# A change to a kernel

A Trainium2 kernel in raw Bass. Each change is traced through the code before it is run; then its result is given, and at the end why.

## The inputs

From the reference program:

~~~python
D_MODEL = 1024
BATCH = 1
SEQ = 2048
DEPTH = 1
MIX_WIDTH = D_MODEL
RET_WIDTH = MIX_WIDTH // 2
CONV_WIDTH = MIX_WIDTH - RET_WIDTH
RET_HEADS = 4
RET_HEAD_DIM = RET_WIDTH // RET_HEADS
CHUNK = 128
CONV_KERNEL = 31
MEM_LEN = 256
XATTN_HEADS = 4
XATTN_HEAD_DIM = D_MODEL // XATTN_HEADS
D_FF = 4 * D_MODEL
ROPE_THETA = 10000.0
EPS = 1e-6
IN_COLS = 4 * RET_WIDTH + 2 * CONV_WIDTH
kernel_name = "hybrid_retention_conformer_xattn_block"
_drawn_inputs = setup_inputs
def setup_inputs(seed: int = 0) -> dict:
    key = jax.random.key(seed)
    ks = jax.random.split(key, 24)
    f32 = jnp.float32
    def nrm(k, shape, scale):
        return jax.random.normal(k, shape, f32) * scale
    def gain(k, shape):
        return 1.0 + 0.05 * jax.random.normal(k, shape, f32)
    g0 = 1.0 - 2.0 ** (-5.0 - np.arange(RET_HEADS, dtype=np.float32))
    base_logit = jnp.asarray(np.log(g0) - np.log1p(-g0), f32)
    return {
        "x": jax.random.normal(ks[0], (BATCH, SEQ, D_MODEL), f32),
        "mem": jax.random.normal(ks[1], (BATCH, MEM_LEN, D_MODEL), f32),
        "positions": jnp.broadcast_to(jnp.arange(SEQ, dtype=jnp.int32), (BATCH, SEQ)),
        "mix_norm_w": gain(ks[2], (DEPTH, D_MODEL)),
        "w_in": nrm(ks[3], (DEPTH, D_MODEL, IN_COLS), D_MODEL ** -0.5),
        "ret_decay_f": base_logit[None] + 0.1 * jax.random.normal(ks[4], (DEPTH, RET_HEADS), f32),
        "ret_decay_b": base_logit[None] + 0.1 * jax.random.normal(ks[5], (DEPTH, RET_HEADS), f32),
        "ret_gn_w": gain(ks[6], (DEPTH, RET_WIDTH)),
        "ret_gn_b": nrm(ks[7], (DEPTH, RET_WIDTH), 0.02),
        "conv_w": nrm(ks[8], (DEPTH, CONV_KERNEL, 1, CONV_WIDTH), CONV_KERNEL ** -0.5),
        "conv_b": nrm(ks[9], (DEPTH, CONV_WIDTH), 0.02),
        "conv_ln_w": gain(ks[10], (DEPTH, CONV_WIDTH)),
        "conv_ln_b": nrm(ks[11], (DEPTH, CONV_WIDTH), 0.02),
        "w_out": nrm(ks[12], (DEPTH, MIX_WIDTH, D_MODEL), MIX_WIDTH ** -0.5),
        "xattn_norm_w": gain(ks[13], (DEPTH, D_MODEL)),
        "mem_norm_w": gain(ks[14], (DEPTH, D_MODEL)),
        "w_xq": nrm(ks[15], (DEPTH, D_MODEL, D_MODEL), D_MODEL ** -0.5),
        "w_xkv": nrm(ks[16], (DEPTH, D_MODEL, 2 * D_MODEL), D_MODEL ** -0.5),
        "w_xo": nrm(ks[17], (DEPTH, D_MODEL, D_MODEL), D_MODEL ** -0.5),
        "mlp_norm_w": gain(ks[18], (DEPTH, D_MODEL)),
        "w_ff1": nrm(ks[19], (DEPTH, D_MODEL, D_FF), D_MODEL ** -0.5),
        "w_ff2": nrm(ks[20], (DEPTH, D_FF, D_MODEL), D_FF ** -0.5),
        "final_norm_w": gain(ks[21], (D_MODEL,)),
    }
def setup_inputs(seed=0):
    import zlib
    import numpy as np
    out = dict(_drawn_inputs(seed))
    spreads = {}
    factors = {'ret_gn_w': 2.829,
     'ret_gn_b': 7.245,
     'conv_b': 3.812,
     'conv_ln_b': 6.903,
     'xattn_norm_w': 8.0,
     'mem_norm_w': 8.0,
     'mlp_norm_w': 6.601}
    for name, (base, spread) in spreads.items():
        noise = np.random.default_rng([zlib.crc32(name.encode()), seed]).standard_normal(out[name].shape)
        drawn = base * np.exp(spread * noise) if base else spread * noise
        out[name] = __import__('jax').numpy.asarray(drawn.astype(out[name].dtype))
    for name, factor in factors.items():
        out[name] = (out[name] * factor).astype(out[name].dtype)
    return out
~~~

## The kernel

This version passes the check below. Parts that the changes do not touch are left out, as marked.

~~~python
from contextlib import ExitStack
import numpy as np
import concourse.bass as bass
from concourse import mybir
F32 = mybir.dt.float32
F32R = mybir.dt.float32r
I32 = mybir.dt.int32
ALU = mybir.AluOpType
ACT = mybir.ActivationFunctionType
AX = mybir.AxisListType
P = 128
ROPE_THETA = 10000.0
# ... lines 13 to 15 left out
def build(nc, x, mem, positions, mix_norm_w, w_in, ret_decay_f, ret_decay_b, ret_gn_w, ret_gn_b,
          conv_w, conv_b, conv_ln_w, conv_ln_b, w_out, xattn_norm_w, mem_norm_w,
          w_xq, w_xkv, w_xo, mlp_norm_w, w_ff1, w_ff2, final_norm_w, rope_freq, out):
    S, D = x.shape[1], x.shape[2]
    M = mem.shape[1]
    KT = D // P
    NC = 512
    NS = S // NC
# ... lines 24 to 30 left out
    HEADS = ret_decay_f.shape[1]
# ... lines 32 to 39 left out
    assert HD == P and CT == HEADS == XH == NS == 4 and KT == 8 and NH == 2 and M == 2 * P and TAPS == 31
    G_MEM = NS * KT
    G_PROJ = G_MEM + KT
    PROJ = [("a", 16, 4), ("V", 0, 1), ("b", 20, 4), ("V", 1, 1), ("q", 0, 4), ("K", 0, 1),
            ("k", 4, 4), ("K", 1, 1), ("v", 8, 4), ("g", 12, 4)]
    GP = sum(b[2] for b in PROJ)
    BP = len(PROJ)
    CUM = [sum(b[2] for b in PROJ[:i]) for i in range(BP + 1)]
# ... lines 48 to 52 left out
    J_HALF0 = HEADS * BP
    J_XQ, J_XO, J_FF = KT, 2 * KT, 3 * KT
    J_PER_HALF = J_FF + FG * 2 * KT
    N_PER_HALF = KT + FG * KT
    H_XQ, H_XO, H_FF = 16, 32, 48
    H_PER_HALF = H_FF + FG * 16
# ... lines 59 to 63 left out
    k_d = nc.dram_tensor("k_d", [KT, P, 2, M], F32).ap()
    v_d = nc.dram_tensor("v_d", [KT, P, 2, M], F32).ap()
    tab_d = nc.dram_tensor("tab_d", [2, P, S], F32).ap()
    es = ExitStack()
    with es:
        def sem(name):
            return es.enter_context(nc.semaphore(name))
        def alloc(stack, name, shape, dt):
            return stack.enter_context(nc.sbuf_tensor(name, shape, dt))
# ... lines 73 to 91 left out
        with ExitStack() as s1:
            xhi = alloc(s1, "xhi", [P, KT, NS, NC], F32R)
            xlo = alloc(s1, "xlo", [P, KT, NS, NC], F32R)
            rs = alloc(s1, "rs", [P, NS, NC], F32)
            rsm = alloc(s1, "rsm", [P, M], F32)
            mhi = alloc(s1, "mhi", [P, KT, M], F32R)
            mlo = alloc(s1, "mlo", [P, KT, M], F32R)
# ... lines 99 to 105 left out
            kz = alloc(s1, "kz", [P, 4, M], F32)
            khl = alloc(s1, "khl", [P, 4, 2, M], F32R)
# ... lines 108 to 113 left out
        with ExitStack() as s2:
# ... lines 115 to 134 left out
            cv_r = b2("cv_r", (P, NC))
        with ExitStack() as s3:
# ... lines 137 to 145 left out
            kh = b3("kh", (P, 2, 2, M), F32R)
# ... lines 147 to 154 left out
            pr = b3("pr", (P, 2, 2, M))
            mx, nb, sm, ri = (b3(n, (P, 8)) for n in ("mx", "nb", "sm", "ri"))
            Y_ORDER = [4, 5, 6, 7, 0, 1, 2, 3]
# ... lines 158 to 163 left out
        w_hi = sem("w_hi")
        w_ready = sem("w_ready")
        mm_done = sem("mm_done")
        bank_free = sem("bank_free")
        x_in = [sem("x_in0"), sem("x_in1")]
# ... lines 169 to 189 left out
        block = es.enter_context(nc.Block())
# ... lines 191 to 194 left out
        p_qs, p_ks, p_qf = sem("p_qs"), sem("p_ks"), sem("p_qf")
# ... lines 196 to 203 left out
        c_in, c_me, c_cen, c_sq, c_va, c_std, c_rc, c_mul, c_aff, c_sig, c_out, c_st = (
            sem(n) for n in ("c_in", "c_me", "c_cen", "c_sq", "c_va", "c_std", "c_rc", "c_mul", "c_aff", "c_sig", "c_out", "c_st"))
# ... lines 206 to 208 left out
        hi_done, lo_done, z_up = sem("hi_done"), sem("lo_done"), sem("z_up")
        sq_done, ss_zero, ss_done = sem("sq_done"), sem("ss_zero"), sem("ss_done")
        n_mm, n_sq, n_rc = sem("n_mm"), sem("n_sq"), sem("n_rc")
        kv_in = sem("kv_in")
        sc_mm, mx_done, nb_done, p_exp, ri_done, p_nrm = (sem(n) for n in ("sc_mm", "mx_done", "nb_done", "p_exp", "ri_done", "p_nrm"))
        pt_mm, pt_hi, pt_lo, o_hi = (sem(n) for n in ("pt_mm", "pt_hi", "pt_lo", "o_hi"))
        zf, f_tr, f_cp = sem("zf"), sem("f_tr"), sem("f_cp")
        f_st = [sem("f_st0"), sem("f_st1")]
        @block.sync
        def _(sp):
            def load_weights(j, slot, src):
                sp.wait_ge(w_ready, j + 1)
                sp.dma_start(wraw[:, slot, :, :], src.rearrange("(k p) m -> p k m", p=P)).then_inc(w_full[slot], 16)
# ... lines 222 to 227 stand in the diff
            sp.dma_start(dec[:, 1, :], ret_decay_b[0:1, :].to_broadcast([P, HEADS])).then_inc(dec_in, 16)
            def proj_weights(c, b):
                kind, col, _ = PROJ[b]
                if kind == "K":
                    src = w_xkv[0, :, bass.ds((2 * c + col) * P, P)]
                elif kind == "V":
                    src = w_xkv[0, :, bass.ds((KT + 2 * c + col) * P, P)]
                else:
                    src = w_in[0, :, bass.ds((c + col) * P, P)]
                load_weights(BP * c + b, b % 2, src)
            proj_weights(0, 0)
# ... lines 239 to 243 left out
            for b in range(2, BP):
                proj_weights(0, b)
            with sp.Fori(1, HEADS) as c:
                for b in range(BP):
# ... lines 248 to 294 left out
            for h in range(HEADS):
# ... lines 296 to 305 left out
                if h + 1 == HEADS:
# ... lines 307 to 310 left out
                    for k in Y_ORDER[:KT - 1]:
# ... lines 312 to 320 left out
            k = Y_ORDER[KT - 1]
# ... lines 322 to 324 left out
            for h in range(2):
                J = J_HALF0 + J_PER_HALF * h
                with sp.Fori(1 - h, KT // 2) as i:
                    for s in range(2):
                        load_weights(J + 2 * i + s, s, w_out[0, :, bass.ds((2 * i + s) * P, P)])
                with sp.Fori(0, KT // 2) as i:
                    for s in range(2):
                        load_weights(J + J_XQ + 2 * i + s, s, w_xq[0, :, bass.ds((2 * i + s) * P, P)])
                with sp.Fori(0, KT // 2) as i:
                    for s in range(2):
                        load_weights(J + J_XO + 2 * i + s, s, w_xo[0, :, bass.ds((2 * i + s) * P, P)])
                with sp.Fori(0, FG) as g:
                    with sp.Fori(0, KT // 2) as i:
                        for s in range(2):
                            load_weights(J + J_FF + 16 * g + 2 * i + s, s,
                                         w_ff1[0, :, bass.ds((KT * g + 2 * i + s) * P, P)])
                    with sp.Fori(0, KT // 2) as i:
                        for s in range(2):
                            load_weights(J + J_FF + 16 * g + KT + 2 * i + s, s,
                                         w_ff2[0, bass.ds(g * D, D), bass.ds((2 * i + s) * P, P)])
        @block.gpsimd
        def _(pool):
# ... lines 347 to 357 left out
            pool.memset(junk[:, 2:3], 0.0).then_inc(w_ready, 2)
            pool.wait_ge(vec_ok, 2)
            def split_weights(j, full, slot, used, norm=None, count=None):
                pool.wait_ge(w_full[slot], full)
                if norm is not None:
                    pool.tensor_tensor(wraw[:, slot, :, :], wraw[:, slot, :, :],
                                       vec[:, norm:norm + KT].unsqueeze(2).to_broadcast([P, KT, P]),
                                       ALU.mult).then_inc(w_scaled, 1)
                    pool.wait_ge(w_scaled, count + 1)
                if used is not None:
                    wait_alone(pool, mm_done, used)
                pool.tensor_scalar(whi[:, slot, :, :], wraw[:, slot, :, :], 1.0, 0.0, ALU.mult, ALU.add).then_inc(w_hi, 1)
                pool.wait_ge(w_hi, j + 1)
                pool.tensor_tensor(wlo[:, slot, :, :], wraw[:, slot, :, :], whi[:, slot, :, :],
                                   ALU.subtract).then_inc(w_ready, 1)
            def proj_split(c, b):
                first = isinstance(c, int) and b < 2
                used = G_PROJ + GP * c + (CUM[b - 1] if b >= 2 else CUM[BP - 1 + b] - GP)
                split_weights(BP * c + b, 16 * (5 * c + b // 2) + 16, b % 2, None if first else used,
                              V_MEM if PROJ[b][0] in "KV" else V_MIX, BP * c + b)
            proj_split(0, 0)
            proj_split(0, 1)
            with pool.Fori(0, NS) as n:
                for k in range(KT):
# ... lines 382 to 384 left out
                    pool.tensor_tensor(xf[:, k % 4, :], xhi[:, k, n, :], xlo[:, k, n, :], ALU.add).then_inc(xf_done, 1)
            for b in range(2, BP):
                proj_split(0, b)
            with pool.Fori(1, HEADS) as c:
                for b in range(BP):
                    proj_split(c, b)
            leave_phase(pool)
            def swapped_k(h):
                pool.wait_ge(l_ks, 32 * h + 32)
                pool.tensor_tensor(ksb[:, :], ksb[:, :], sin_t[:, :], ALU.mult).then_inc(p_ks, 1)
            def swapped(h):
                swapped_k(h)
                pool.wait_ge(l_qs, 32 * h + 32)
                pool.tensor_tensor(qsb[:, :], qsb[:, :], sin_t[:, :], ALU.mult).then_inc(p_qs, 1)
            def decayed_q(h):
                pool.wait_ge(q_rot, h + 1)
                if not isinstance(h, int):
                    pool.wait_ge(y_mm, 4 * h)
                for dst, xi in ((q_f, xi_f), (q_b, xi_b)):
                    pool.tensor_tensor(dst[:, :].rearrange("p (c q) -> p c q", q=P),
                                       q_rot_b[:, :].rearrange("p (c q) -> p c q", q=P),
                                       xi[:, bass.ds(h, 1), :].to_broadcast([P, CH, P]), ALU.mult).then_inc(p_qf, 1)
            def silu(h):
                for i in range(4):
                    pool.wait_ge(sgd, 4 * h + i + 1)
                    pool.tensor_tensor(sg[:, i, :], gb[:, i * NC:(i + 1) * NC], sg[:, i, :], ALU.mult).then_inc(gate, 1)
            def gated(h):
                for i in range(4):
# ... lines 413 to 418 stand in the diff
            pool.wait_ge(l_tab, 32)
            swapped_k(0)
            pool.wait_ge(mm_done, G_HALF0)
            pool.wait_ge(bank_free, G_HALF0 + G0)
            pool.iota(io_t[:, 0, :], pattern=[[1, P]], base=0, channel_multiplier=-1,
                      allow_small_or_imprecise_dtypes=True).then_inc(iot, 1)
            pool.iota(io_s[:, 0, :], pattern=[[1, P]], base=1, channel_multiplier=0,
                      allow_small_or_imprecise_dtypes=True).then_inc(iot, 1)
            pool.iota(io_s[:, 1, :], pattern=[[-1, P]], base=P, channel_multiplier=0,
                      allow_small_or_imprecise_dtypes=True).then_inc(iot, 1)
            pool.iota(io_c[:, 0:1], pattern=[[1, 1]], base=P - 1, channel_multiplier=-1,
                      allow_small_or_imprecise_dtypes=True).then_inc(iot, 1)
            pool.iota(io_c[:, 1:2], pattern=[[1, 1]], base=0, channel_multiplier=1,
                      allow_small_or_imprecise_dtypes=True).then_inc(iot, 1)
            pool.wait_ge(l_qs, 32)
            pool.tensor_tensor(qsb[:, :], qsb[:, :], sin_t[:, :], ALU.mult).then_inc(p_qs, 1)
            pool.wait_ge(dec_act, 2 + 4 * HEADS)
            decayed_q(0)
# ... lines 437 to 448 stand in the diff
                G = G_HALF0 + G_PER_HALF * h
                N = J_HALF0 + N_PER_HALF * h
                L = 16 * (J_HALF0 // 2) + 16 * (J_PER_HALF // 2) * h + 16
                with pool.Fori(1 - h, KT // 2) as i:
                    for s in range(2):
                        split_weights(J + 2 * i + s, L + 16 * i, s, G + 4 * i + 2 * s - 2)
                for hh in range(XH):
                    for r in range(2):
                        used = G + (2 * (KT - 2 + r) + 2 if hh == 0 else G_XQ + 8 * (hh - 1) + 2 * r + 2)
                        split_weights(J + J_XQ + 2 * hh + r, L + 16 * (4 + hh), r, used, V_XN, N + 2 * hh + r)
                for s in range(2):
                    split_weights(J + J_XO + s, L + 16 * 8, s, G + G_XQ + 24 + 2 * s + 2)
                with pool.Fori(1, KT // 2) as i:
                    for s in range(2):
                        split_weights(J + J_XO + 2 * i + s, L + 16 * 8 + 16 * i, s, G + G_XO + 4 * i + 2 * s - 2)
                with pool.Fori(0, FG) as g:
                    with pool.Fori(0, KT // 2) as i:
                        for s in range(2):
                            split_weights(J + J_FF + 16 * g + 2 * i + s, L + 16 * 12 + 128 * g + 16 * i, s,
                                          G + G_FF + 32 * g + 4 * i + 2 * s - 2, V_MLP, N + KT + KT * g + 2 * i + s)
                    with pool.Fori(0, KT // 2) as i:
                        for s in range(2):
                            split_weights(J + J_FF + 16 * g + KT + 2 * i + s, L + 16 * 12 + 128 * g + 64 + 16 * i, s,
# ... lines 472 to 484 stand in the diff
                pe.wait_ge(bank_free, g + 1)
            pe.wait_ge(consts, 10)
            pe.wait_ge(vec_in, 16 * 11)
            pe.transpose(ps[:, 4, 0:60], vrow[0:60, :], ident[0:60, 0:60]).then_inc(vec_mm, 1)
            pe.transpose(ps[:, 5, 0:TAPS * CT], trow[0:TAPS * CT, :],
                         ident[0:TAPS * CT, 0:TAPS * CT]).then_inc(vec_mm, 1)
            with pe.Fori(0, NS) as n:
                for k in range(KT):
                    if k % 4 == 0:
                        pe.wait_ge(x_in[k // 4], 16 * n + 16)
                    bank_ready(KT * n + k)
# ... lines 496 to 500 left out
            for n in range(NS):
                pe.wait_ge(ssq_done, 2 + KT * (n + 1))
                pe.matmul(ps[:, 4 + n, :], mean_mat[:, :], rs[:, n, :], start=True, stop=True).then_inc(stat_mm, 1)
            pe.wait_ge(mem_in, 16)
            for k in range(KT):
                bank_ready(G_MEM + k)
                for t in range(2):
                    last = pe.transpose(ps[:, k % 4, t * P:(t + 1) * P], memt[:, t, k * P:(k + 1) * P], ident[:, :])
                last.then_inc(mm_done, 1)
            pe.wait_ge(ssq_done, 2 + KT * (NS + 1))
            pe.wait_ge(stat_sq, 1)
            pe.matmul(ps[:, 4, 0:M], mean_mat[:, :], rsm[:, :], start=True, stop=True).then_inc(stat_mm, 1)
# ... lines 513 to 526 stand in the diff
                        pe.wait_ge(kv_lo, 4 * c)
                        for t in range(2):
                            last = pe.transpose(ps[:, 6 + r, t * P:(t + 1) * P], kz[:, r, t * P:(t + 1) * P], ident[:, :])
                        last.then_inc(vt_mm0, 1)
            leave_phase(pe)
            def key_tokens(h):
                pe.wait_ge(k_rot, h + 1)
                for i in range(4):
                    for c in range(4):
                        cc = 4 * i + c
                        last = pe.transpose(ps[:, 4 + i, c * P:(c + 1) * P], k_rot_b[:, cc * P:(cc + 1) * P], ident[:, :])
# ... lines 538 to 546 left out
            def core(h):
                pe.wait_ge(v2, 2 * h + 1)
                if not isinstance(h, int) or h:
                    pe.wait_ge(std, h)
                    pe.wait_ge(c_std, h)
                for i in range(4):
                    for c in range(4):
                        cc = 4 * i + c
                        last = pe.matmul(ps[:, i, c * P:(c + 1) * P], k_tok[:, cc, :], v_f[:, cc, :], start=True, stop=True)
                    last.then_inc(kvf_mm, 1)
                pe.wait_ge(v2, 2 * h + 2)
                if not isinstance(h, int) or h:
                    pe.wait_ge(y_mul, 4 * h)
                for i in reversed(range(4)):
                    for c in range(4):
                        cc = 4 * i + c
                        last = pe.matmul(ps[:, 4 + i, c * P:(c + 1) * P], k_tok[:, cc, :], v_b[:, cc, :], start=True, stop=True)
                    last.then_inc(kvb_mm, 1)
                pe.wait_ge(q_rot, h + 1)
                pe.wait_ge(f_scan, 15 * h + 15)
                for i in range(4):
                    for c in range(4):
                        cc = 4 * i + c
                        last = pe.matmul(ps[:, i, c * P:(c + 1) * P], k_rot_b[:, cc * P:(cc + 1) * P],
                                         q_rot_b[:, cc * P:(cc + 1) * P], start=True, stop=True)
                    last.then_inc(s_mm, 1)
                pe.wait_ge(b_scan, 15 * h + 15)
                pe.wait_ge(p_qf, 2 * h + 2)
                for i in range(4):
                    pe.wait_ge(s_ev, 4 * h + i + 1)
                    for c in range(4):
                        cc = 4 * i + c
                        o = ps[:, 4 + i, c * P:(c + 1) * P]
                        pe.matmul(o, v_tok[:, cc, :], sT[:, cc, :], start=True, stop=False)
                        pe.matmul(o, st_f[:, cc, :], q_f[:, cc * P:(cc + 1) * P], start=False, stop=False)
                        last = pe.matmul(o, st_b[:, cc, :], q_b[:, cc * P:(cc + 1) * P], start=False, stop=True)
                    last.then_inc(y_mm, 1)
                for i in range(4):
                    pe.wait_ge(y_ev, 4 * h + i + 1)
                    pe.matmul(ps[:, i, :], mean_mat[:, :], y_b[:, i, :], start=True, stop=True).then_inc(me_mm, 1)
# ... lines 587 to 604 left out
            with pe.Fori(0, HEADS - 1) as h:
                core(h)
# ... lines 607 to 611 left out
            core(HEADS - 1)
            norms(HEADS - 1)
            spread(HEADS - 1)
            leave_phase(pe)
            def stats(h, count, first):
                pe.wait_ge(ss_done, 2 + count)
                if first is not None:
                    first()
                for n in range(NH):
                    pe.matmul(ps[:, 4 + n, :], mean_mat[:, :], ssq[:, n, :], start=True, stop=True).then_inc(n_mm, 1)
            for h in range(2):
                G = G_HALF0 + G_PER_HALF * h
                J = J_HALF0 + J_PER_HALF * h
# ... lines 625 to 635 stand in the diff
                    pe.wait_ge(ysp_lo, KT * h + Y_ORDER.index(k) + 1)
                if h == 0:
                    mix(0, ready=split_done)
                with pe.Fori(1, KT // 2) as i:
                    mix(i)
# ... lines 641 to 651 stand in the diff
                        n = u // 2
                        pe.wait_ge(lo_done, H + H_XQ + 4 * hh + 3 + n)
                        pe.wait_ge(p_exp, 2 * U + 2 * u + 2)
                        for t in range(2):
                            o = ps[:, 4 + u % 2, t * M:(t + 1) * M]
                            tt = 2 * (u % 2) + t
                            for r in range(2):
                                a, b = (q[:, 6 + r, n, tt * P:(tt + 1) * P] for q in (ahi, alo))
                                pe.matmul(o, a, kh[:, r, 0, :], start=(r == 0), stop=False)
                                pe.matmul(o, a, kh[:, r, 1, :], start=False, stop=False)
                                last = pe.matmul(o, b, kh[:, r, 0, :], start=False, stop=(r == 1))
# ... lines 663 to 671 left out
                    def outputs(n):
                        pe.wait_ge(pt_lo, U + 2 * n + 4)
                        for d in range(2):
                            bank_ready(G + G_XQ + 8 * hh + 4 + 2 * n + d)
# ... lines 676 to 692 left out
                with pe.Fori(0, KT // 2) as i:
                    product(i, G + G_XO, J + J_XO, ahi, alo, lambda k: released(pe, G + G_XQ + 8 * (k // 2) + 6 + k % 2))
                stats(h, Q_PER_HALF * h + 32, lambda: pe.wait_ge(p_exp, 32 * h + 32 + 4))
                with pe.Fori(0, FG) as g:
                    with pe.Fori(0, KT // 2) as i:
                        product(i, G + G_FF + 32 * g, J + J_FF + 16 * g, bhi, blo,
                                lambda k: pe.wait_ge(lo_done, H + H_XO + 2 * k + 2))
                    with pe.Fori(0, KT // 2) as i:
                        product(i, G + G_FF + 32 * g + 16, J + J_FF + 16 * g + KT, ahi, alo,
                                lambda k: pe.wait_ge(lo_done, H + H_FF + 16 * g + 2 * k + 2))
                stats(h, Q_PER_HALF * h + 48, lambda: pe.wait_ge(n_sq, 6 * h + 4))
                if h == 0:
                    mix(0, 1, lambda k: pe.wait_ge(ysp_lo, KT + Y_ORDER.index(k) + 1))
# ... lines 706 to 717 left out
        @block.scalar
        def _(act):
# ... lines 720 to 734 left out
            for n in range(NS):
                for k in range(KT):
                    g = KT * n + k
                    act.wait_ge(mm_done, g + 1)
                    if k % 4 == 3 and n + 1 < NS:
                        s = k // 4
                        act.dma_start(xt[:, s, :, :], xr[n + 1, :, :, s * (D // 2):(s + 1) * (D // 2)]).then_inc(x_in[s], 16)
                    act.activation(xhi[:, k, n, :], ps[:, k % 4, :], ACT.Copy).then_inc(hi0, 1)
# ... lines 743 to 747 left out
            for k in range(KT):
                g = G_MEM + k
                act.wait_ge(mm_done, g + 1)
                act.activation(mhi[:, k, :], ps[:, k % 4, 0:M], ACT.Copy).then_inc(hi0, 1)
                act.wait_ge(ssq_done, g + 1)
                act.activation(sq0[:, k % 2, 0:M], ps[:, k % 4, 0:M], ACT.Square).then_inc(sq0_done, 1)
            act.wait_ge(stat_mm, NS + 1)
            act.activation(rsm[:, :], ps[:, 4, 0:M], ACT.Sqrt, bias=eps[:, :], scale=P / D).then_inc(stat_sq, 1)
            with act.Fori(0, HEADS) as c:
# ... lines 757 to 763 left out
                def high(b, slot):
                    act.wait_ge(kv_st[slot], 16 * c)
                    if slot < 2:
                        act.wait_ge(vt_mm0, 2 * c + slot + 1)
                        act.activation(khl[:, slot, 0, :], ps[:, 6 + slot, 0:M], ACT.Copy).then_inc(kv_hi, 1)
                    else:
                        last_of(b)
                        act.activation(khl[:, slot, 0, :], kz[:, slot, :], ACT.Copy).then_inc(kv_hi, 1)
                def store_kv(slot, order):
                    act.wait_ge(kv_lo, 4 * c + order + 1)
                    dst = (v_d if slot < 2 else k_d)[2 * c + slot % 2]
                    act.dma_start(dst, khl[:, slot, :, :].bitcast(F32)).then_inc(kv_st[slot], 16)
# ... lines 776 to 827 left out
            def spreads(h):
# ... lines 829 to 842 left out
                act.activation(cv_r[:, :], ps[:, 2, :], ACT.Sqrt, bias=eps[:, :], scale=P / CW).then_inc(c_std, 1)
# ... lines 844 to 872 left out
            split_high(0, Y_ORDER[:KT - 1])
# ... lines 874 to 876 left out
            split_high(0, Y_ORDER[KT - 1:])
            leave_phase(act)
            act.wait_ge(phase, 5 * 2)
            for h in range(2):
                G = G_HALF0 + G_PER_HALF * h
                H = H_PER_HALF * h
# ... lines 883 to 895 left out
                with act.Fori(h, KT // 2) as i:
                    residual(i, G, H, Q)
                norm_sqrt(0)
                with act.Fori(0, XH) as hh:
                    U = 16 * h + 4 * hh
                    act.wait_ge(mm_done, G + G_XQ + 8 * hh)
                    act.dma_start(kh[:, :, :, :].bitcast(F32), k_d[bass.ds(2 * hh, 2)].rearrange("r p a m -> p r a m")).then_inc(kv_in, 16)
                    act.dma_start(vh[:, :, :, :, :].rearrange("p d a m k -> p d a (m k)").bitcast(F32),
                                  v_d[bass.ds(2 * hh, 2)].rearrange("r p a m -> p r a m")).then_inc(kv_in, 16)
                    for r in range(2):
                        for n in range(NH):
                            e = 4 * hh + 2 * r + n
                            released(act, G + G_XQ + 8 * hh + 2 * r + n)
                            act.activation(ahi[:, 6 + r, n, :], z[:, n, :], ACT.Copy).then_inc(hi_done, 1)
                    def o_high(n):
                        for d in range(2):
                            act.wait_ge(mm_done, G + G_XQ + 8 * hh + 4 + 2 * n + d + 1)
                            act.activation(ahi[:, 2 * hh + d, n, :], ps[:, 2 * n + d, :], ACT.Copy).then_inc(o_hi, 1)
                    def exponents(u):
                        act.wait_ge(nb_done, U + u + 1)
                        for t in range(2):
                            c = 2 * u + t
                            act.activation(pr[:, u % 2, t, :], ps[:, 4 + u % 2, t * M:(t + 1) * M], ACT.Exp, bias=nb[:, c:c + 1],
                                           scale=XSCALE, accum_out=sm[:, c:c + 1]).then_inc(p_exp, 1)
                    def probs_high(u):
                        act.wait_ge(pt_mm, U + u + 1)
                        act.activation(pth[:, :, (u % 2) * M:(u % 2 + 1) * M],
# ... lines 923 to 925 left out
                    if h:
                        for slot in range(2):
                            act.wait_ge(f_st[slot], 64)
# ... lines 929 to 936 left out
                with act.Fori(0, KT // 2) as i:
                    residual(i, G + G_XO, H + H_XO, Q + 16)
# ... lines 939 to 949 left out
                if h == 0:
                    act.wait_ge(mm_done, G + G_FF + 32 * (FG - 1) + 16)
                    for k in Y_ORDER:
# ... lines 953 to 960 left out
                if h == 0:
                    act.wait_ge(mm_done, G + G_PER_HALF)
                    split_high(1, Y_ORDER)
# ... lines 964 to 983 left out
        @block.vector
        def _(dve):
# ... lines 986 to 998 left out
            step(dve.reciprocal(lg[:, 5], lg[:, 2]), 5)
# ... lines 1000 to 1008 left out
            with dve.Fori(0, NS) as n:
                for k in range(KT):
                    g = KT * n + k
                    dve.wait_ge(sq0_done, g + 1)
                    dve.tensor_tensor(xlo[:, k, n, :], ps[:, k % 4, :], xhi[:, k, n, :], ALU.subtract).then_inc(bank_free, 1)
                    dve.wait_ge(ssq_done, g + 2)
                    dve.tensor_tensor(rs[:, n, :], rs[:, n, :], sq0[:, k % 2, :], ALU.add).then_inc(ssq_done, 1)
            for n in range(NS - 1):
                dve.wait_ge(stat_sq, n + 1)
                dve.reciprocal(rs[:, n, :], rs[:, n, :]).then_inc(stat_rc, 1)
            for k in range(KT):
                g = G_MEM + k
                dve.wait_ge(sq0_done, g + 1)
                dve.tensor_tensor(mlo[:, k, :], ps[:, k % 4, 0:M], mhi[:, k, :], ALU.subtract).then_inc(bank_free, 1)
                dve.wait_ge(ssq_done, g + 2)
                dve.tensor_tensor(rsm[:, :], rsm[:, :], sq0[:, k % 2, 0:M], ALU.add).then_inc(ssq_done, 1)
            dve.wait_ge(stat_sq, NS)
            dve.reciprocal(rs[:, NS - 1, :], rs[:, NS - 1, :]).then_inc(stat_rc, 1)
            dve.wait_ge(stat_sq, NS + 1)
            dve.reciprocal(rsm[:, :], rsm[:, :]).then_inc(stat_rc, 1)
# ... lines 1029 to 1031 left out
            with dve.Fori(0, HEADS) as c:
# ... lines 1033 to 1037 left out
                def evac_kv(b, slot):
                    g = CUM[b]
                    dve.wait_ge(mm_done, G + g + 1)
                    dve.tensor_tensor(kz[:, slot, :], ps[:, g % 4, 0:M], rsm[:, :], ALU.mult).then_inc(bank_free, 1)
                def low(slot, order):
                    dve.wait_ge(kv_hi, 4 * c + order + 1)
                    src = ps[:, 6 + slot, 0:M] if slot < 2 else kz[:, slot, :]
                    dve.tensor_tensor(khl[:, slot, 1, :], src, khl[:, slot, 0, :], ALU.subtract).then_inc(kv_lo, 1)
                def tap(t):
                    src = upad[:, t:t + S]
                    dve.wait_ge(conv_step, TAPS * c + t)
                    if t == 0:
                        dve.wait_ge(acc_st, 16 * c)
                        for slot in range(4):
                            dve.wait_ge(xf_st[slot], 16 * NS * KT // 4)
# ... lines 1053 to 1118 left out
            def rotate_k(h):
                dve.wait_ge(l_k, 16 * h + 16)
                dve.tensor_tensor(kb_[:, :], kb_[:, :], cos_t[:, :], ALU.mult).then_inc(r_k, 1)
                dve.wait_ge(r_k, h + 1)
                dve.wait_ge(p_ks, h + 1)
                dve.tensor_tensor(k_rot_b[:, :], kb_[:, :], ksb[:, :], ALU.add).then_inc(k_rot, 1)
            def rotate_q(h):
                dve.wait_ge(l_q, 16 * h + 16)
                dve.tensor_tensor(qb_[:, :], qb_[:, :], cos_t[:, :], ALU.mult).then_inc(r_q, 1)
                dve.wait_ge(r_q, h + 1)
                dve.wait_ge(p_qs, h + 1)
                dve.tensor_tensor(q_rot_b[:, :], qb_[:, :], qsb[:, :], ALU.add).then_inc(q_rot, 1)
            def weighted_values(h):
                dve.wait_ge(vt_ev, 4 * h + 4)
                if not isinstance(h, int):
                    dve.wait_ge(kvb_mm, 4 * h)
                dve.tensor_scalar(v_f[:, :, :], v_tok[:, :, :], zeta[:, 0, bass.ds(h, 1)], None, ALU.mult).then_inc(v2, 1)
                dve.tensor_scalar(v_b[:, :, :], v_tok[:, :, :], zeta[:, 1, bass.ds(h, 1)], None, ALU.mult).then_inc(v2, 1)
            def core(h):
                dve.wait_ge(y_mm, 4 * h)
                for c in range(CH - 1):
                    if c % 4 == 0:
                        dve.wait_ge(kvf_mm, 4 * h + c // 4 + 1)
                    dve.wait_ge(f_scan, 15 * h + c)
                    dve.scalar_tensor_tensor(out=st_f[:, c + 1, :], in0=st_f[:, c, :], scalar=gch[:, 0, bass.ds(h, 1)],
                                             in1=ps[:, c // 4, (c % 4) * P:(c % 4 + 1) * P],
                                             op0=ALU.mult, op1=ALU.add).then_inc(f_scan, 1)
                for m in range(CH - 1):
                    c = CH - 1 - m
                    if m % 4 == 0:
                        dve.wait_ge(kvb_mm, 4 * h + m // 4 + 1)
                    dve.wait_ge(b_scan, 15 * h + m)
                    dve.scalar_tensor_tensor(out=st_b[:, c - 1, :], in0=st_b[:, c, :], scalar=gch[:, 1, bass.ds(h, 1)],
                                             in1=ps[:, 4 + c // 4, (c % 4) * P:(c % 4 + 1) * P],
                                             op0=ALU.mult, op1=ALU.add).then_inc(b_scan, 1)
                for i in range(4):
# ... lines 1155 to 1161 stand in the diff
                dve.wait_ge(c_me, h + 1)
                for c in range(CT):
                    dve.scalar_tensor_tensor(out=cv[:, c, :], in0=ps[:, 1, :], scalar=-float(P) / CW, in1=cv[:, c, :],
                                             op0=ALU.mult, op1=ALU.add).then_inc(c_cen, 1)
                if between is not None:
# ... lines 1167 to 1174 stand in the diff
                for i in range(4):
# ... lines 1176 to 1183 stand in the diff
                for c in range(CT):
                    dve.wait_ge(c_mul, CT * h + c + 1)
                    dve.tensor_scalar(cv[:, c, :], cv[:, c, :], vec[:, V_LNW + c:V_LNW + c + 1], vec[:, V_LNB + c:V_LNB + c + 1],
                                      ALU.mult, ALU.add).then_inc(c_aff, 1)
            def split_low(h, tiles):
                for k in tiles:
                    dve.wait_ge(ysp_hi, KT * h + Y_ORDER.index(k) + 1)
                    dve.tensor_tensor(alo[:, k, :, :], y_stage[:, k, :, :], ahi[:, k, :, :], ALU.subtract).then_inc(ysp_lo, 1)
            dve.wait_ge(l_tab, 32)
            rotate_k(0)
            decay_masks()
            dve.memset(st_f[:, 0, :], 0.0).then_inc(zero_st, 1)
            dve.memset(st_b[:, CH - 1, :], 0.0).then_inc(zero_st, 1)
            rotate_q(0)
            weighted_values(0)
# ... lines 1199 to 1213 stand in the diff
            dve.memset(junk[:, 4:5], 0.0).then_inc(ss_done, 2)
            dve.memset(junk[:, 5:6], 0.0).then_inc(pt_lo, 2)
            for h in range(2):
                G = G_HALF0 + G_PER_HALF * h
                H = H_PER_HALF * h
                Q = Q_PER_HALF * h
                def residual(i, g, hb, qb):
                    for s in range(2):
                        for n in range(NH):
                            e = 4 * i + 2 * s + n
                            m = 2 * i + s
# ... lines 1225 to 1227 left out
                            dve.tensor_tensor(blo[:, m, n, :], res[:, m, n, :], bhi[:, m, n, :], ALU.subtract).then_inc(lo_done, 1)
# ... lines 1229 to 1231 left out
                def norm_recip(count):
                    for n in range(NH):
                        dve.wait_ge(n_sq, 6 * h + count + n + 1)
                        dve.reciprocal(rstd[:, n, :], rstd[:, n, :]).then_inc(n_rc, 1)
# ... lines 1236 to 1245 left out
                with dve.Fori(h, KT // 2) as i:
                    residual(i, G, H, Q)
                norm_recip(0)
                zero_sums(1)
                with dve.Fori(0, XH) as hh:
                    U = 16 * h + 4 * hh
                    for r in range(2):
                        for n in range(NH):
                            e = 2 * r + n
                            dve.wait_ge(mm_done, G + G_XQ + 8 * hh + e + 1)
                            dve.tensor_tensor(z[:, n, :], ps[:, e, :], rstd[:, n, :], ALU.mult).then_inc(bank_free, 1)
                            dve.wait_ge(hi_done, H + H_XQ + 4 * hh + e + 1)
                            dve.tensor_tensor(alo[:, 6 + r, n, :], z[:, n, :], ahi[:, 6 + r, n, :], ALU.subtract).then_inc(lo_done, 1)
# ... lines 1259 to 1264 left out
                    def normalise(u):
                        dve.wait_ge(p_exp, 2 * U + 2 * u + 6)
                        dve.reciprocal(ri[:, 2 * u:2 * u + 2], sm[:, 2 * u:2 * u + 2]).then_inc(ri_done, 1)
# ... lines 1268 to 1271 left out
                    def probs_low(u):
                        cols = slice((u % 2) * M, (u % 2 + 1) * M)
# ... lines 1274 to 1276 left out
                    def o_low(n):
                        for d in range(2):
                            dve.wait_ge(o_hi, 16 * h + 4 * hh + 2 * n + d + 1)
                            dve.tensor_tensor(alo[:, 2 * hh + d, n, :], ps[:, 2 * n + d, :], ahi[:, 2 * hh + d, n, :],
# ... lines 1281 to 1295 left out
                with dve.Fori(0, KT // 2) as i:
                    residual(i, G + G_XO, H + H_XO, Q + 16)
                norm_recip(2)
                zero_sums(2)
                def hidden(g):
                    with dve.Fori(0, KT // 2) as i:
                        for s in range(2):
                            for n in range(NH):
# ... lines 1304 to 1310 left out
                                dve.wait_ge(hi_done, H + H_FF + 16 * g + e + 1)
                                dve.tensor_tensor(alo[:, 2 * i + s, n, :], z[:, n, :], ahi[:, 2 * i + s, n, :],
                                                  ALU.subtract).then_inc(lo_done, 1)
# ... lines 1314 to 1331 left out
                if h == 0:
                    split_low(1, Y_ORDER)
# ... lines 1334 to 1362 left out
~~~

## The check

Each version is built for the chip and then run in the instruction-level simulator with its race detector on. The run must end, and the outputs must be finite and agree with the reference within bounds. A version can fail by a data race, a semaphore race, a deadlock, NaN or inf, wrong values, a read of memory that it has not written, or a refusal by the build. The simulator fills memory that was never written with NaN and refuses most reads of bytes that still belong to an earlier tile.

## Change 1, to the kernel above

~~~diff
--- before.py
+++ after.py
@@ -222,6 +222,7 @@
             xr = x.rearrange("b (n s p) d -> n p (b s) d", s=4, p=P)
             for s in range(2):
                 sp.dma_start(xt[:, s, :, :], xr[0, :, :, s * (D // 2):(s + 1) * (D // 2)]).then_inc(x_in[s], 16)
+            sp.wait_ge(x_in[0], 16)
             sp.dma_start(memt[:, :, :], mem.rearrange("b (s p) d -> p (b s) d", p=P)).then_inc(mem_in, 16)
             sp.dma_start(freq[:, :], rope_freq).then_inc(tab_in, 16)
             sp.dma_start(dec[:, 0, :], ret_decay_f[0:1, :].to_broadcast([P, HEADS])).then_inc(dec_in, 16)
@@ -413,6 +414,7 @@
                     pool.wait_ge(gate, 4 * h + i + 1)
                     pool.wait_ge(y_aff, 4 * h + i + 1)
                     pool.tensor_tensor(y_b[:, i, :], y_b[:, i, :], sg[:, i, :], ALU.mult).then_inc(y_out, 1)
+            def conv_silu(h):
                 for c in range(CT):
                     pool.wait_ge(c_sig, CT * h + c + 1)
                     pool.tensor_tensor(cv[:, c, :], cv[:, c, :], cv_w[:, c % 2, :], ALU.mult).then_inc(c_out, 1)
@@ -437,12 +439,19 @@
             silu(0)
             for s in range(2):
                 split_weights(J_HALF0 + s, 16 * (J_HALF0 // 2) + 16, s, G_HALF0)
-            with pool.Fori(0, HEADS - 1) as h:
-                swapped(h + 1)
+            swapped(1)
+            with pool.Fori(0, HEADS - 2) as h:
                 decayed_q(h + 1)
                 gated(h)
+                swapped(h + 2)
+                conv_silu(h)
                 silu(h + 1)
+            decayed_q(HEADS - 1)
+            gated(HEADS - 2)
+            conv_silu(HEADS - 2)
+            silu(HEADS - 1)
             gated(HEADS - 1)
+            conv_silu(HEADS - 1)
             leave_phase(pool)
             for h in range(2):
                 J = J_HALF0 + J_PER_HALF * h
@@ -472,13 +481,18 @@
                                           G + G_FF + 32 * g + 16 + 4 * i + 2 * s - 2)
         @block.tensor
         def _(pe):
-            def gemm(bank, slot, hi, lo, n, before=None, order=range(KT)):
+            def gemm(bank, slot, hi, lo, n, before=None, order=range(KT), block=None):
                 o = ps[:, bank, 0:n]
+                if block is not None:
+                    pe.wait_ge(w_hi, block + 1)
                 for k in order:
                     if before is not None:
                         before(k)
                     nc.tensor.matmul(o, whi[:, slot, k, :], hi(k), start=(k == order[0]), stop=False)
                     nc.tensor.matmul(o, whi[:, slot, k, :], lo(k), start=False, stop=False)
+                if block is not None:
+                    pe.wait_ge(w_ready, block + 3)
+                for k in order:
                     last = nc.tensor.matmul(o, wlo[:, slot, k, :], hi(k), start=False, stop=(k == order[-1]))
                 last.then_inc(mm_done, 1)
             def bank_ready(g):
@@ -513,14 +527,14 @@
             released(pe, G_PROJ - 1)
             with pe.Fori(0, HEADS) as c:
                 for b, (kind, col, groups) in enumerate(PROJ):
-                    pe.wait_ge(w_ready, BP * c + b + 3)
                     for n in range(groups):
                         g = CUM[b] + n
                         bank_ready(G_PROJ + GP * c + g)
+                        fresh = BP * c + b if n == 0 else None
                         if kind in "KV":
-                            gemm(g % 4, b % 2, lambda k: mhi[:, k, :], lambda k: mlo[:, k, :], M)
+                            gemm(g % 4, b % 2, lambda k: mhi[:, k, :], lambda k: mlo[:, k, :], M, block=fresh)
                         else:
-                            gemm(g % 4, b % 2, lambda k, n=n: xhi[:, k, n, :], lambda k, n=n: xlo[:, k, n, :], NC)
+                            gemm(g % 4, b % 2, lambda k, n=n: xhi[:, k, n, :], lambda k, n=n: xlo[:, k, n, :], NC, block=fresh)
                     if b >= 2 and PROJ[b - 1][0] == "V":
                         r = PROJ[b - 1][1]
                         released(pe, G_PROJ + GP * c + CUM[b - 1])
@@ -625,11 +639,10 @@
                 H = H_PER_HALF * h
                 def product(i, g, j, hi, lo, ready, order=range(KT)):
                     for s in range(2):
-                        pe.wait_ge(w_ready, j + 2 * i + s + 3)
                         for n in range(NH):
                             bank_ready(g + 4 * i + 2 * s + n)
                             gemm(2 * s + n, s, lambda k: hi[:, k, n, :], lambda k: lo[:, k, n, :], NC,
-                                 ready if s == 0 and n == 0 else None, order)
+                                 ready if s == 0 and n == 0 else None, order, j + 2 * i + s if n == 0 else None)
                 def mix(i, h=h, ready=None):
                     product(i, G_HALF0 + G_PER_HALF * h, J_HALF0 + J_PER_HALF * h, ahi, alo, ready, Y_ORDER)
                 def split_done(k, h=h):
@@ -641,11 +654,11 @@
                 stats(h, Q_PER_HALF * h + 16, (lambda: pe.wait_ge(f_cp, 16 * h)) if h else None)
                 with pe.Fori(0, XH) as hh:
                     for r in range(2):
-                        pe.wait_ge(w_ready, J + J_XQ + 2 * hh + r + 3)
                         for n in range(NH):
                             bank_ready(G + G_XQ + 8 * hh + 2 * r + n)
                             gemm(2 * r + n, r, lambda k: bhi[:, k, n, :], lambda k: blo[:, k, n, :], NC,
-                                 (lambda k: pe.wait_ge(lo_done, H + 2 * k + 2)) if r == n == 0 else None)
+                                 (lambda k: pe.wait_ge(lo_done, H + 2 * k + 2)) if r == n == 0 else None,
+                                 block=J + J_XQ + 2 * hh + r if n == 0 else None)
                     U = 16 * h + 4 * hh
                     pe.wait_ge(kv_in, 128 * h + 32 * hh + 32)
                     def scores(u):
@@ -1155,7 +1168,7 @@
                     dve.wait_ge(s_mm, 4 * h + i + 1)
                     dve.tensor_tensor(sT[:, 4 * i:4 * i + 4, :], ps[:, i, :].rearrange("p (c q) -> p c q", c=4),
                                       dmask[:, h, :].unsqueeze(1).to_broadcast([P, 4, P]), ALU.mult).then_inc(s_ev, 1)
-            def norm(h, between=None, late=None):
+            def norm(h, between=None):
                 for i in range(4):
                     dve.wait_ge(me_mm, 4 * h + i + 1)
                     dve.tensor_tensor(y_b[:, i, :], y_b[:, i, :], ps[:, i, :], ALU.subtract).then_inc(cen, 1)
@@ -1167,8 +1180,6 @@
                     between()
                 dve.wait_ge(std, h + 1)
                 dve.reciprocal(rec[:, :], rec[:, :]).then_inc(rc, 1)
-                dve.wait_ge(c_std, h + 1)
-                dve.reciprocal(cv_r[:, :], cv_r[:, :]).then_inc(c_rc, 1)
                 for i in range(4):
                     dve.wait_ge(bc_mm, 4 * h + i + 1)
                     dve.tensor_tensor(y_b[:, i, :], y_b[:, i, :], ps[:, 4 + i, :], ALU.mult).then_inc(y_mul, 1)
@@ -1176,8 +1187,9 @@
                     dve.wait_ge(y_mul, 4 * h + i + 1)
                     dve.tensor_scalar(y_b[:, i, :], y_b[:, i, :], vec[:, bass.ds(V_GNW + h, 1)], vec[:, bass.ds(V_GNB + h, 1)],
                                       ALU.mult, ALU.add).then_inc(y_aff, 1)
-                if late is not None:
-                    late()
+            def conv_norm(h):
+                dve.wait_ge(c_std, h + 1)
+                dve.reciprocal(cv_r[:, :], cv_r[:, :]).then_inc(c_rc, 1)
                 dve.wait_ge(c_rc, h + 1)
                 for c in range(CT):
                     dve.tensor_tensor(cv[:, c, :], cv[:, c, :], cv_r[:, :], ALU.mult).then_inc(c_mul, 1)
@@ -1199,15 +1211,24 @@
             dve.wait_ge(dec_act, 2 + 4 * HEADS + 2)
             step(dve.tensor_scalar(dmask[:, :, :], dmask[:, :, :], KSCALE, None, ALU.mult), 12 + HEADS)
             dve.wait_ge(zero_st, 2)
-            with dve.Fori(0, HEADS - 1) as h:
-                core(h)
+            def next_rotation(h):
                 dve.wait_ge(s_mm, 4 * h + 4)
                 dve.wait_ge(p_qf, 2 * h + 2)
                 rotate_k(h + 1)
                 rotate_q(h + 1)
+            core(0)
+            next_rotation(0)
+            norm(0, lambda: weighted_values(1))
+            with dve.Fori(1, HEADS - 1) as h:
+                core(h)
+                conv_norm(h - 1)
+                next_rotation(h)
                 norm(h, lambda: weighted_values(h + 1))
             core(HEADS - 1)
-            norm(HEADS - 1, late=lambda: split_low(0, Y_ORDER[:KT - 1]))
+            conv_norm(HEADS - 2)
+            norm(HEADS - 1)
+            split_low(0, Y_ORDER[:KT - 1])
+            conv_norm(HEADS - 1)
             split_low(0, Y_ORDER[KT - 1:])
             leave_phase(dve)
             dve.wait_ge(phase, 5 * 2)
~~~

### Trace

1. Hunks in order.
 - sync: a wait `x_in[0] >= 16` before the `memt` load.
 - gpsimd: `gated` loses its conv loop, now `conv_silu` (`cv`, `cv_w`, `c_sig`, `c_out`).
 - gpsimd loop: `swapped(1)` is hoisted, the loop runs over 0 to 1 with `swapped(h + 2)`, and heads 2 and 3 are peeled, with `decayed_q(HEADS - 1)` called on a Python integer (`q_f`, `q_b`, `p_qf`).
 - tensor: `gemm` waits on `w_hi` for the `whi` products and on `w_ready` for the `wlo` products. Three call sites drop their `w_ready` wait and pass `block`.
 - vector: `norm` loses its conv tail and `late`, and `conv_norm` is new (`cv_r`, `cv`, `c_rc`, `c_mul`, `c_aff`).
 - vector loop: head 0 is peeled, and `conv_norm(h - 1)` follows `core(h)`. At the end `split_low` stands between `norm(3)` and `conv_norm(3)`.

2. The sync wait. The first load increments `x_in[0]` by 16. The scalar engine's next load into it comes after `mm_done` of k = 3, and the PE waits `x_in[0] >= 16` before that group. The second increment therefore cannot supply the first 16, and the wait always ends.

3. `gemm` and its counts. For block j, gpsimd does `whi ... then_inc(w_hi, 1)`, waits `w_hi >= j + 1`, then writes `wlo` with `then_inc(w_ready, 1)`. `w_ready` starts with 2, so block j complete means j + 3.
 - Block 0: hi products wait for `w_hi` 1, lo products for `w_ready` 3. Block 39: 40 and 42. Both match.
 - Could gpsimd overwrite `whi` early? The `used` wait on `mm_done` precedes it and is unchanged; `mm_done` is raised by the last `wlo` matmul of a group.
 - Gpsimd reading `whi` while the PE reads it is two reads.

4. Accumulation order in `gemm`. The first matmul is `start=(k == order[0])` in the first loop; the last is `stop=(k == order[-1])` in the second. The group stays in one bank and no other group opens in between, so the sum is the same set of 24 products. The positional call in `product` is `before, order, block`, matching the signature. Groups with n > 0 pass None and follow n = 0 of the same block on the PE queue. The PE may now hold a bank while waiting for `w_ready`, but `split_weights` waits only for the load, `w_scaled` and older `mm_done`, so no cycle forms.

5. Vector, head 0 peeled. `norm(0, lambda: weighted_values(1))` passes the integer 1, and `weighted_values` has `if not isinstance(h, int): dve.wait_ge(kvb_mm, 4 * h)`. The wait for `kvb_mm >= 4` is therefore skipped before `v_f` and `v_b` are rewritten. Is the PE finished reading head 0's values? In `core(0)`, c = 12 waits `kvf_mm >= 4` and m = 12 waits `kvb_mm >= 4` on the same queue. Those two waits close it.

6. Vector, delayed conv. Does `core(1)` need something produced only after `conv_norm(0)`? From the other engines it needs `y_mm`, `kvf_mm`, `kvb_mm` and `s_mm`. Up to `s_mm`, the PE's `core(1)` waits `v2 >= 3` and `v2 >= 4`, `std >= 1`, `c_std >= 1`, `y_mul >= 4`, `q_rot >= 2` and the forward scan. The vector engine supplies its share in `norm(0)` and `next_rotation(0)`, and the scan in `core(1)` itself; `std` and `c_std` do not need `c_aff`. The scalar engine's full order is left out. `cv_r` for head 1 needs `c_va`, which follows `c_cen` of head 1, issued after `conv_norm(0)` whose affine waited for `c_mul`. No fault in the printed lines.

7. Vector tail. `split_low` on seven tiles already preceded the `cv_r` multiplies through `late`; only the reciprocal moves behind it, and it still waits `c_std >= 4`. `c_rc >= 4` is then waited for before the multiplies.

8. Gpsimd, `swapped(h + 2)` before `conv_silu(h)`. At h = 0 it waits `l_ks >= 96`. The buffer is free once `k_rot` reaches 2, in `next_rotation(0)`, before `norm(0)`. Whether the load queue issues this load before waiting for head 0's `c_out` stands in omitted lines; a cycle is possible there, but nothing printed shows it.

9. Gpsimd, `decayed_q(HEADS - 1)`. Does the peeled call keep its guard? The body is `pool.wait_ge(q_rot, h + 1)` followed by `if not isinstance(h, int): pool.wait_ge(y_mm, 4 * h)`. Before, head 3 came from the loop variable plus one, not an integer, and waited `y_mm >= 12`. Now h is the integer 3 and only `q_rot >= 4` remains.
 - The writes go to `q_f` and `q_b`, single buffers also used for head 2.
 - The readers are the PE matmuls of `core(2)`: `st_f[:, cc, :], q_f[...]` and `st_b[:, cc, :], q_b[...]`, whose completion is `y_mm` 9 to 12.

10. Is `y_mm >= 12` implied by something else, as in step 5?
 - `q_rot` 4 comes from `next_rotation(2)`, which waits `s_mm >= 12`, `p_qf >= 6`, `p_ks >= 4` and `p_qs >= 4`. The PE raises `s_mm` 12 before any y matmul of head 2.
 - Vector `core(2)` waits only `y_mm >= 8` at its top. Its last acts are the `s_ev` increments, which release the y matmuls rather than follow them.
 - `conv_norm(1)` waits on `c_std` and its own counts, from head 1.
 - On gpsimd the predecessors are `gated(1)`, `swapped(3)`, `conv_silu(1)` and `silu(2)`. The first two carry no head 2 output. `conv_silu(1)` and `silu(2)` wait for scalar sigmoids of chunk 1 and of the head 2 gate, neither computed from head 2's y. An omitted scalar order with `y_ev` of head 2 ahead of one of them could supply the edge.
 So the printed chain leaves gpsimd free to write `q_f` while the PE reads it for head 2.

11. The other integer calls. `decayed_q(0)` has no earlier reader. The loop calls `decayed_q(h + 1)` for heads 1 and 2 remain non-integer and wait for 4 and 8. The PE's `core(HEADS - 1)` tests `or h`, so its waits survive. `swapped`, `gated`, `conv_silu` and `silu` have no such branch. Only head 3 loses a guard.

12. Weighing. The engines run independently and only semaphores order them, as the Trainium skill's architecture page states. The lost `y_mm >= 12` wait before the rewrite of `q_f` and `q_b` is the leading fault, an unordered write after read that a race detector should report. Second is the possible cycle of step 8, hidden in the load queue and met earlier if real. Remaining doubt is the unseen scalar order. The forecast is a data race on `q_f`/`q_b` between gpsimd and the PE.

Verdict before the run: it fails with a data race (chance of passing: 19 in 100).

### Result

The version failed with a data race.

~~~text
RaceCondition: Single-core race (core 0)
WRITE(q_f) without proper synchronization with prior op READ(q_f) which is PE instruction #3233, but this WRITE is only synchronized with PE instructions through #3231.
Prior Instruction I-2834 :  PE Matmult out=[dt.float32@ps_set+2048:[[4096, 128], [1, 128]]] in=[dt.float32@q_f_set:[[2048, 128], [1, 128]], dt.float32@st_f_set:[[2048, 128], [1, 128]]] start_tensor_calc=False stop_tensor_calc=False tile_size=(128, 128) tile_position=(0, 0) 
Current Instruction I-1198 :  PL TensorTensor wait:S[q_rotd]>=4 out=[dt.float32@q_f_set:[[2048, 128], [1, 2048]]] in=[dt.float32@q_rot_set:[[2048, 128], [1, 2048]], dt.float32@xi_f_set+384:[[512, 128], [0, 16], [1, 128]]] op=AluOpType.mult  update:S[p_qf]++1
~~~

## Trying a fix

Step 9 found it: I-1198 is the `q_f` write of `decayed_q(HEADS - 1)`, waiting `S[q_rotd]>=4` (h = 3, `xi_f_set+384`), against PE read #3233, synchronized only through #3231. The repair must restore `y_mm >= 12`; the guard in `decayed_q` covers `q_f` and `q_b`.

~~~diff
--- before.py
+++ after.py
@@ -400,5 +400,5 @@
             def decayed_q(h):
                 pool.wait_ge(q_rot, h + 1)
-                if not isinstance(h, int):
+                if not isinstance(h, int) or h:
                     pool.wait_ge(y_mm, 4 * h)
                 for dst, xi in ((q_f, xi_f), (q_b, xi_b)):
~~~

The peeled call now waits `y_mm >= 12`, so all PE reads of head 2's `q_f` and `q_b` precede both writes. `decayed_q(0)` stays unguarded. Those matmuls need only `p_qf >= 6`, the scans and `s_ev`, all obtainable before this wait, so no cycle is added. `weighted_values(1)` remains covered by the waits of vector `core(0)`. The remaining risk is a hidden fault in head 3, the delayed convolution tail or the later `gemm` blocks, where much of the scalar and load order is left out. Chance of passing: 77 in 100.

The patched version passed the check.

The run confirms that `or h`, which makes the peeled call wait for `y_mm >= 12`, cures the race; the patched version was not run on a chip. It gives up no part of the change. The forecast's "need only" is false: `core(2)` on the PE also waits first for `v2`, `std`, `c_std`, `y_mul >= 8` and `q_rot >= 3`. `weighted_values` has the same integer test and could be mended likewise, though `core(0)` covers its skipped wait.

## Why change 1 failed

Before the change, head 3 reached `decayed_q` as a loop register plus one, and the guard's wait protected the single buffers. A Python integer takes the other branch when the program is built. The rule comes from the code and the message. The Trainium skill's architecture page says that engines run in parallel and only semaphores order them, so a chip could feed head 3's queries into head 2's products (not run).

The trace in hindsight. The forecast was right, and by the right cause. Steps 9 and 10 decided it, and both hold. Step 11's "Only head 3 loses a guard" is too broad: it holds for `decayed_q`, while `weighted_values(1)` loses its guard as well, harmlessly, as step 5 shows. Step 4's "waits only" leaves out `w_hi`, which `split_weights` also waits for; gpsimd raises it itself, so no cycle comes of it. Step 8's possible cycle at `l_ks >= 96` rested on left-out load lines. The patched version keeps that order and ends, so it does not deadlock in the simulator. Step 10's doubt over the omitted scalar order is settled by the message. Steps 6 and 12 also leaned on unseen scalar lines.

To carry over. When any trip of a loop is peeled into a call with a Python integer, evaluate every `isinstance(h, int)` guard in each called helper for that integer, and look for another wait that implies the one skipped.
